# A change to a kernel

A Trainium2 kernel in raw Bass. Each change is traced through the code before it is run; then its result is given, and at the end why.

## The inputs

From the reference program:

~~~python
D_MODEL = 1024
BATCH = 1
SEQ = 256
DEPTH = 1
HEAD_DIM = 64
N_BRANCHES = 4
BRANCH_WIDTH = D_MODEL // 4
A_HEADS = BRANCH_WIDTH // HEAD_DIM
A_PATTERNS = ((128, 1), (512, 4), (2048, 16))
A_BLOCK = 128
B_HEADS = BRANCH_WIDTH // HEAD_DIM
B_LATENT = D_MODEL // 16
IDX_HEADS = 8
IDX_DIM = 32
TOPK_MAX = 256
TOPK_DIV = 4
Q_BLOCK = 128
C_HEADS = 4
C_KEY_DIM = 32
C_VAL_DIM = BRANCH_WIDTH // C_HEADS
C_GATE_RANK = 16
C_GATE_TAU = 16.0
C_CHUNK = 64
D_HEADS = 4
D_HEAD_SIZE = BRANCH_WIDTH // D_HEADS
D_DECAY_RANK = 16
D_ICLR_RANK = 16
D_GATE_RANK = 32
D_GN_EPS = 64e-5
D_IN_WIDTH = 3 * BRANCH_WIDTH + D_DECAY_RANK + D_ICLR_RANK + D_GATE_RANK
RPB_BUCKETS = 32
RPB_MAX_DIST = 2048
RPB_HEADS = A_HEADS + B_HEADS
MOE_GROUPS = 4
MOE_PER_GROUP = 8
MOE_EXPERTS = MOE_GROUPS * MOE_PER_GROUP
MOE_TOPK = 2
MOE_HIDDEN = 256
DN_ALPHA = (2 * DEPTH) ** 0.25
DN_BETA = (8 * DEPTH) ** -0.25
LN_EPS = 1e-5
IN_WIDTH = sum(w for _, w in IN_SPLITS)
DEPTH_2 = 2
GRID_W = 64
def setup_inputs(seed=0):
    out = dict(first_inputs(seed))
    for name, value in second_inputs(seed + 1).items():
        if name != "x":
            out[name + "_2"] = value
    return out
def setup_inputs(seed=0):
    import zlib
    import numpy as np
    out = dict(_drawn_inputs(seed))
    spreads = {}
    factors = {'b_kv_gain': 5.534,
     'c_a_up': 2.863,
     'c_norm_gain': 4.887,
     'd_w2': 4.626,
     'd_a0': 6.289,
     'd_k_k': 8.0,
     'd_k_a': 4.491,
     'd_gn_w': 6.473,
     'd_gn_b': 8.0,
     'ln_b': 3.063,
     'router_g_bias': 8.0,
     'router_e_bias': 7.97,
     'ctx_2': 5.646,
     'l0_q_gain_2': 8.0,
     'l0_k_gain_2': 8.0,
     'l0_rpb_2': 8.0,
     'l0_ln1_b_2': 2.796,
     'l0_conv_b_2': 8.0,
     'l0_ln2_b_2': 2.796,
     'l1_cq_gain_2': 8.0,
     'l1_ckv_gain_2': 8.0,
     'l1_w_uq_2': 5.625,
     'l1_ln1_b_2': 2.926,
     'l1_conv_b_2': 36.273,
     'l1_ln2_b_2': 2.868}
    for name, (base, spread) in spreads.items():
        noise = np.random.default_rng([zlib.crc32(name.encode()), seed]).standard_normal(out[name].shape)
        drawn = base * np.exp(spread * noise) if base else spread * noise
        out[name] = __import__('jax').numpy.asarray(drawn.astype(out[name].dtype))
    for name, factor in factors.items():
        out[name] = (out[name] * factor).astype(out[name].dtype)
    return out
~~~

## The kernel

This version passes the check below. Parts that the changes do not touch are left out, as marked.

~~~python
import math
from contextlib import ExitStack
import numpy as np
import concourse.bass as bass
from concourse import mybir
F32 = mybir.dt.float32
F32R = mybir.dt.float32r
I32 = mybir.dt.int32
ALU = mybir.AluOpType
ACT = mybir.ActivationFunctionType
AX = mybir.AxisListType
P = 128
D = 1024
KC = D // P
S = 256
NBANK = 8
RING = 6
SPLIT_RING = 3
BLOCKS = 8
TILE = BLOCKS * P
NP = 4
NEG = -1e30
HEAD_SCALE = 64 ** -0.5
# ... lines 24 to 27 left out
EXPERTS = 32
# ... lines 29 to 33 left out
FF = 22
HF = FF // 2
ADA = 6 * D
# ... lines 37 to 39 left out
ADA_GROUPS = ADA // 1024
LN_N = {"a": 256, "b": 256, "c": 512, "d": 512, "e": 256, "f": 256}
LN_GAIN = {"a": "ln1", "b": "ln2", "c": "l0ln1", "d": "l0ln2", "e": "l1ln1", "f": "l1ln2"}
LN_NEXT = {"b": (0, 0), "c": (0, 1), "d": (1, 0), "e": (1, 1)}
# ... lines 44 to 46 left out
ADA_BANK, MODS_BANK = 5, 7
# ... lines 48 to 60 left out
IN_BLOCKS = ["small", "dr0", "dr1", "dk0", "dk1", "dv0", "dv1", "iq0", "iq1", "ik", "ckv", "bq0", "bq1", "cq", "ck",
             "cv0", "cv1", "cg0", "cg1", "aq0", "aq1", "ak0", "ak1", "av0", "av1"]
# ... lines 63 to 65 left out
def gates_(m, *ns):
    return [("gate", m, n) for n in ns]
def ada_(n):
    return [("ada",)] * n
NEAR = 5
BESIDE = {
    "lora": ins_("small", "dr0", "dr1", "dk0"),
    "kk": ins_("dk1", "dv0", "dv1"),
    "feat": ins_("iq0", "iq1", "ik", "ckv") + ada_(2),
    "split": ins_("bq0", "bq1") + ada_(2),
    "Z1": ins_("cq") + ada_(1),
# ... lines 77 to 85 left out
for _c in range(NCH):
    for _w in ("X", "U", "Yc"):
        BESIDE[f"{_w}{_c}"] = ada_(1)
# ... lines 89 to 104 stand in the diff
def early_stream():
    items, pair = [], 0
    for work in BESIDE.values():
        for w in work:
            if w[0] == "in":
                items += [("in", IN_BLOCKS.index(n)) for n in (w[1], IN_PAIRS.get(w[1])) if n]
            elif w[0] == "gate":
                items.append(("gate", 4 * w[1] + w[2]))
            else:
                items += [("ada", 2 * pair), ("ada", 2 * pair + 1)]
                pair += 1
    for m in range(KC + 1):
        if m < KC:
            items.append(("branch", m))
# ... lines 119 to 136 stand in the diff
    order = []
# ... lines 138 to 143 left out
def moe_stream():
    order, items = moe_blocks(), []
# ... lines 146 to 161 left out
    at, out = 0, {}
# ... lines 163 to 170 left out
PARAM_ITEMS = [("kv_gain", 1), ("c_a_bias", 1), ("c_norm_gain", 2), ("d_mu", 7), ("d_w0", 2), ("d_a0", 2),
# ... lines 172 to 178 left out
               ("lora", 256), ("w_uv", 256), ("router", 288), ("router_bias", 36), ("rpb_rows", 8)]
# ... lines 180 to 194 stand in the diff
        slot_at[t], earlier[t] = q, held_by.get(q)
# ... lines 196 to 199 left out
    def run_end(t):
        while t < n_tiles and (t in split_at) == ((t - 1) in split_at or t == 0):
            t += 1
# ... lines 203 to 209 stand in the diff
        return end
    def split_in_step(step, n):
        return split_at[early["gate", gate_tiles(step)[n]]] + 1
    with ExitStack() as ctx:
        def sb(name, shape, dtype=F32):
            return ctx.enter_context(nc.sbuf_tensor(name, shape, dtype))
# ... lines 216 to 218 left out
        def sem(name):
            if name not in sems:
                sems[name] = ctx.enter_context(nc.semaphore(name))
            return sems[name]
        ring = sb("ring", [P, RING, TILE])
        w_hi = sb("w_hi", [P, SPLIT_RING, TILE], F32R)
        w_lo = sb("w_lo", [P, SPLIT_RING, TILE], F32R)
        w_extra = nc.alloc_sbuf_tensor_at("w_extra", [P, 6, TILE], F32, offset=nc.sbuf_base - 4 * 2 * SPLIT_RING * TILE)
        con = sb("con", [P, NCONST])
        par = sb("par", [P, NPARAM])
# ... lines 229 to 235 left out
        MOD = sb("MOD", [P, 2, 48, 2])
        SC1 = sb("SC1", [P, 2, 2, 8, 2])
        SV = sb("SV", [P, 96])
# ... lines 239 to 241 left out
        ps = [ctx.enter_context(nc.psum_tensor(f"bank{b}", [P, 512], F32))[:, :] for b in range(NBANK)]
        def c_(name):
            o, n = CONST[name]
            return con[:, o:o + n]
        def p_(name):
            o, n = PARAM[name]
            return par[:, o:o + n]
# ... lines 249 to 286 left out
        cU = Arena(AR, arena_n, a1.at)
# ... lines 288 to 293 stand in the diff
        att1_diag = bA.take(4, P)
        att1_R = bA.take(2, P)
        c_at = bA.at - 2 * P
        bA.at = 8192
# ... lines 298 to 418 left out
        def slot(t):
            q = slot_at[t]
            return ring[:, q, :] if q < RING else BIG[:, (q - RING) * TILE:(q - RING + 1) * TILE]
        def landed_in(eng, t):
            eng.wait_ge(w_ready[slot_at[t]], landed[t])
# ... lines 424 to 427 left out
        w_free = sem("ring_slots_freed")
        w_high = sem("weight_high_parts")
        w_split = sem("weight_tiles_split")
        w_used = sem("split_tiles_used")
# ... lines 432 to 491 left out
        def add(*names):
            plan.extend(names)
# ... lines 494 to 550 left out
        L0_ORDER = [("l0in", m) for m in range(7)] + [("qms", m) for m in range(5)] \
# ... lines 552 to 570 stand in the diff
        add(*att_order("att3"))
        add_before_norm("e", [("l1out", m) for m in range(KC)])
# ... lines 573 to 578 stand in the diff
        job, at, uses = {}, 0, [0] * NBANK
        moe_uses = None
        turn = NBANK
        for name in plan:
# ... lines 583 to 585 left out
            if name == "EIGHT_BANKS":
                turn = NBANK
# ... lines 588 to 594 stand in the diff
                job["mods"] = (MODS_BANK, uses[MODS_BANK])
                continue
            if name == "MOE":
                moe_uses, at = list(uses), 0
# ... lines 599 to 603 left out
        def bank(eng, name):
            b, use = job[name]
            eng.wait_ge(bank_ready[b], use)
            return ps[b]
        def evacuated(eng, name):
            b, use = job[name]
            eng.wait_ge(bank_free[b], use)
        def frees(ins, name):
            ins.then_inc(bank_free[job[name][0]], 1)
# ... lines 613 to 664 left out
        def _(gp_):
            def diagonals(st):
                diag = att1_diag if st == "att1" else att2_diag
                for p in range(len(att_pairs[st])):
                    gp_.wait_ge(sem("att_recip"), before_[st] // 2 + p + 1)
                    if p >= 2:
                        b, use = job[(st, "O", p - 2)]
                        gp_.wait_ge(bank_ready[b], use)
# ... lines 673 to 677 left out
            gp_.dma_start(scr_t5, rows8[0:8, :].unsqueeze(1).broadcast_to([8, 16, 512])).then_inc(sem("t5_rows"), 16)
            gp_.wait_ge(sem("t5_rows"), 16)
# ... lines 680 to 682 left out
            for i in range(2):
# ... lines 684 to 689 stand in the diff
            gp_.dma_start(XC[:, :, S:2 * S], ctxin.rearrange("k p t -> p k t")).then_inc(sem("ctx_in"), 16)
            def z_total(which):
                z, _ = ln_bufs(which)
                acc = lnst[:, 2, 0:LN_N[which]]
                for k in range(1, KC - 2):
                    for m in ((0, 1) if k == 1 else (k,)):
                        gp_.wait_ge(sem("z_written"), LN_AFTER[which] + m + 1)
                    if k > 1:
                        gp_.wait_ge(sem("z_added"), Z_ADDED[which] + k - 1)
                    nc.gpsimd.tensor_tensor(acc, z[:, 0, :] if k == 1 else acc, z[:, k, :], ALU.add)\
                        .then_inc(sem("z_added"), 1)
            def corrected(which):
                z, sq = ln_bufs(which)
                evacuated(gp_, ("delta", which))
                for k in range(3, KC):
                    gp_.wait_ge(sem("z_written" if k == KC - 1 else "centred"),
# ... lines 706 to 718 left out
            for h in range(8):
                for i in range(2):
                    for r in range(2):
# ... lines 722 to 724 left out
                        gp_.dma_start(dst, src).then_inc(sem("na_bias"), 16)
            gp_.wait_ge(sem("moe_table"), 1)
            for k in range(KC):
                evacuated(gp_, ("gx", k))
            for n, b in enumerate(moe_order):
                at = gp_.value_load(i_starts[0:1, b:b + 1], min_val=0, max_val=2 * S)
                if n >= 2:
                    gp_.wait_ge(sem("moe_gu"), n - 1)
                nc.gpsimd.tensor_copy(Xb[:, n % 2, :, :], Xs[:, :, bass.ds(at, SLOTS)]).then_inc(sem("moe_x"), 1)
# ... lines 734 to 741 left out
            z_total("f")
# ... lines 743 to 752 stand in the diff
                    state["at"] += 1
                if use > 1:
                    pe.wait_ge(bank_free[b], use - 1)
                return ps[b]
            def mm(o, lhsT, rhs, start=True, stop=True, done=None, **kw):
                ins = nc.tensor.matmul(o, lhsT, rhs, start=start, stop=stop, **kw)
                note(ins, done)
            def note(ins, done):
                if done is not None:
                    ins.then_inc(bank_ready[job[done][0]], 1)
# ... lines 763 to 768 stand in the diff
                    more = 0
                    if state["pending"] is not None:
                        assert state["pending"][0] is free
                        more = state["pending"][1]
                    state["pending"] = (free, state["held"] + more)
                    state["held"] = 0
            def tile(stage, n):
# ... lines 776 to 782 stand in the diff
                    else:
# ... lines 784 to 808 left out
            def transpose(o, i, ident, done=None):
                note(nc.tensor.transpose(o, i, ident), done)
            ident = c_("ident")
# ... lines 812 to 825 stand in the diff
                    n, q = ada["pair"] // 4, ada["pair"] % 4
                    if q == 0:
                        if n == 0:
                            pe.wait_ge(sem("cond_ready"), 1)
                        open_(("ada", n))
                    b = ps[job[("ada", n)][0]]
                    for odd in range(2):
                        k = 2 * q + odd
                        w = tile("ada", n * KC + k)
                        for half in range(2):
                            r0 = 64 * odd + 32 * half
                            mm(b[r0:r0 + 32, :], cond_st[:, k, :], w[:, half * 512:(half + 1) * 512], q == 0, q == 3,
                               ("ada", n) if k == KC - 1 and half else None, tile_position=(0, r0))
# ... lines 839 to 844 stand in the diff
# ... lines 845 to 877 left out
                    w = tile("l1uk", j // 4)
# ... lines 879 to 949 left out
            def idle_products(o, count):
                for _ in range(count):
                    mm(o[:, 0:S], c_("ones"), c_("causal")[:, 0:S])
            def norm_sums(which):
# ... lines 954 to 970 left out
                           k == KC - 1, ("var", which) if k == KC - 1 and j == 3 else None, tile_position=(0, 32 * j))
# ... lines 972 to 974 left out
                else:
                    late, delta = open_(("late", which)), open_(("delta", which))
                    def late_sum(k):
                        for j in range(4):
                            mm(late[32 * j:32 * j + 32, 0:q], c_("ones")[:, 0:32], z[:, k, j * q:(j + 1) * q],
                               k == KC - 2, k == KC - 1, ("late", which) if k == KC - 1 and j == 3 else None,
                               tile_position=(0, 32 * j))
# ... lines 982 to 991 left out
# ... lines 992 to 999 stand in the diff
                    quarter = c_("heads_c")[:, 64 * j:64 * j + 64]
                    for half in range(2):
# ... lines 1002 to 1018 stand in the diff
            for name, r0, k in (("dw", R_W, 16), ("da", R_A, 16), ("dg", R_G, 32)):
# ... lines 1020 to 1024 left out
            mm(b[:, 0:S], p_("lora")[R_C:R_C + 16, 0:P], small_act[R_C:R_C + 16, :], done="ca",
               tile_position=(96, 0))
# ... lines 1027 to 1183 left out
            pe.wait_ge(sem("c_sq"), 1)
# ... lines 1185 to 1191 stand in the diff
                        b = open_(("br", m, half))
# ... lines 1193 to 1254 left out
                    return tile("moe", tile_at[b, q])
# ... lines 1256 to 1335 left out
                    w = tile("l0in", n)
# ... lines 1337 to 1346 left out
            for k in range(KC):
                w = tile("l0in", 14 + k // 2)
                cs = slice((k % 2) * 512, (k % 2 + 1) * 512)
                for t in range(4):
# ... lines 1351 to 1356 stand in the diff
            for n in range(13, 5, -1):
                evacuated(pe, ("l0in", n))
# ... lines 1359 to 1364 stand in the diff
                b = open_(("l0out", m))
# ... lines 1366 to 1368 left out
            def ffn(l, n):
                x = in_split(n)
                u = [u_hi[:, :, 0:n], u_lo[:, :, 0:n]]
                for half, part in enumerate("AB"):
                    chunks = range(UP_A) if half == 0 else range(UP_A, FF)
                    for j in chunks:
                        names = [(f"l{l}g", j), (f"l{l}v", j)]
                        if j == 0:
                            split_pair(names, f"l{l}upA", 0, x, [open_(nm)[:, 0:n] for nm in names], KC * (2 * l + 1))
# ... lines 1378 to 1383 stand in the diff
                        b = open_((f"l{l}down", half, m))
                        split_linear((f"l{l}down", half, m), f"l{l}down{part}", m * HF, HF, u, b[:, 0:n],
                                     None if m else (sem("ff_split"), l * FF + half * HF))
# ... lines 1387 to 1396 left out
                w = tile("l1uv", hf)
# ... lines 1398 to 1409 left out
                        split_product(b[:, q * S:(q + 1) * S], tile("l1uq", n // BLOCKS), n % BLOCKS, cq_hi[:, k, :],
                                      cq_lo[:, k, :], k == 0, k == 5,
                                      bank_ready[job[("uq", m)][0]] if q and k == 5 else None)
            def query_turned(m):
                b = open_(("qrope", m))
                evacuated(pe, ("uq", m))
# ... lines 1416 to 1421 stand in the diff
                mm(b, c_("ones"), ckv_sq1[:, k, :], k == 0, k == 1, "ckvms1" if k == 1 else None)
# ... lines 1423 to 1462 left out
        def _(act):
            seq = [0]
            chain = sem("act_seq")
            def step(ins, name=None):
                if name is None:
                    seq[0] += 1
                    ins.then_inc(chain, 1)
                    act.wait_ge(chain, seq[0])
                else:
                    counts[name] = counts.get(name, 0) + 1
                    ins.then_inc(sem(name), 1)
                    act.wait_ge(sem(name), counts[name])
# ... lines 1475 to 1482 left out
            def feed_to(end):
                for i in range(fed[0], end):
                    t = split_order[i]
                    landed_in(act, t)
                    if i >= SPLIT_RING:
                        act.wait_ge(w_used, i - SPLIT_RING + 1)
                    f(w_hi[:, i % SPLIT_RING, :], ring[:, t % RING, :], ACT.Copy).then_inc(w_high, 1)
                fed[0] = max(fed[0], end)
            ada_n = [0]
            def ada_out(count):
                for _ in range(count):
# ... lines 1494 to 1499 stand in the diff
                Pb, PT = (att1_P, att1_PT) if st == "att1" else (att2_P, att2_PT)
# ... lines 1501 to 1534 left out
            def layer_norm(which):
# ... lines 1536 to 1565 left out
                if which not in LN_NEXT:
                    name = LN_GAIN[which]
                    for k in range(KC):
                        scaled(k)
                        tell(f(X1[:, k, :], z[:, k, :], ACT.Identity, bias=p_(name + "b")[:, k:k + 1],
# ... lines 1571 to 1576 stand in the diff
                    if k < KC:
# ... lines 1578 to 1580 left out
                        for t in range(n // S):
                            ts = slice(t * S, (t + 1) * S)
                            ins = f(lnst[:, k % 3, ts], z[:, k, ts], ACT.Identity, bias=MOD[:, l, 24 * part + k, t:t + 1],
                                    scale=SC1[:, l, part, k, t:t + 1])
                        tell(ins, "h_raw")
# ... lines 1586 to 1591 stand in the diff
                tell(f(lnst[:, k % 3, S:2 * S], XC[:, k, S:2 * S], ACT.Identity, bias=MOD[:, 0, k, 1:2],
                       scale=SC1[:, 0, 0, k, 1:2]), "ctx_raw")
# ... lines 1594 to 1788 left out
            def load_extra(e):
# ... lines 1790 to 1794 left out
                for part, (q, n) in enumerate(((0, 4), (4, 2))):
                    src = wall[bass.ds(expert * 6 + (moe0 + q), n)].rearrange("k p c -> p k c")
                    act.dma_start(w_extra[:, q:q + n, :], src, cond=needed,
                                  bounds_check="skip_entire_dma").then_inc(extra_ready[part], 16)
            for n in range(MOE_BLOCKS):
                act.wait_ge(sem("moe_gu"), n + 1)
                f(m_h, ps[0][:, 0:P], ACT.Copy).then_inc(sem("moe_h"), 1)
# ... lines 1802 to 1805 left out
                f(m_selT[:, n % 3, :], ps[3][:, 0:S], ACT.Copy).then_inc(sem("moe_selT"), 1)
                if n in extra_after:
# ... lines 1808 to 1814 stand in the diff
            feed("l0in", 0)
            layer_norm("b")
            for n in range(18):
# ... lines 1818 to 1837 left out
# ... lines 1838 to 1845 stand in the diff
                    if norm and m == KC - 1 and n == S:
# ... lines 1847 to 1961 left out
        def _(dve):
# ... lines 1963 to 1979 left out
            def step(ins, name=None):
                if name is None:
                    seq[0] += 1
                    ins.then_inc(chain, 1)
                    dve.wait_ge(chain, seq[0])
                else:
                    counts[name] = counts.get(name, 0) + 1
                    ins.then_inc(sem(name), 1)
                    dve.wait_ge(sem(name), counts[name])
# ... lines 1989 to 2065 left out
                    frees(V.tensor_tensor(lnst[:, 0, 0:q], b[:, 0:q], lnst[:, 1, 0:q], ALU.subtract), ("var", which))
# ... lines 2067 to 2354 left out
            ys_low(3, 3)
# ... lines 2356 to 2379 stand in the diff
                tell(rest(mg_lo[:, m, :], mergedT[:, m, :], mg_hi[:, m, :]), "merged_split")
# ... lines 2381 to 2518 left out
            for n in range(MOE_BLOCKS + 1):
# ... lines 2520 to 2524 left out
                if n:
                    dve.wait_ge(sem("moe_y"), n)
                    V.tensor_copy(m_y, ps[2][:, 0:S]).then_inc(sem("moe_y_out"), 1)
# ... lines 2528 to 2534 stand in the diff
                    context_low(n - CTX_FROM - 1)
# ... lines 2536 to 2560 left out
            for m in range(5):
# ... lines 2562 to 2564 left out
                step(V.tensor_tensor(Q0[:, m, 0:S], Q0[:, m, 0:S], c_("cos64"), ALU.mult))
                step(V.tensor_tensor(Q0[:, m, 0:S], Q0[:, m, 0:S], tq[:, m, 0:S], ALU.add), "q0_roped")
                if m in (1, 3):
# ... lines 2568 to 2573 stand in the diff
                b = bank(dve, ("centre", which))
# ... lines 2575 to 2585 left out
            def residual(name, n, normed, stage=None, norm=None):
                zz, _ = ln_bufs("c" if n == 512 else "e")
# ... lines 2588 to 2609 left out
            def ffn(l, n):
                ns = n // S
# ... lines 2612 to 2615 left out
                for half, part in enumerate("AB"):
# ... lines 2617 to 2622 stand in the diff
                        g = gp[:, j % 2, 0:ns, :]
# ... lines 2624 to 2656 left out
            frees(V.tensor_scalar(lnst[:, 1, :], bank(dve, "ckvms1"), 1.0 / 256, 1e-6, ALU.mult, ALU.add), "ckvms1")
            feed("l1in", 4)
# ... lines 2659 to 2664 stand in the diff
            t = lnst[:, 2, 0:S]
            frees(V.tensor_tensor(t, bank(dve, "krope")[:, 0:S], c_("sinm"), ALU.mult), "krope")
# ... lines 2667 to 2674 left out
            frees(V.tensor_scalar(lnst[:, 0, 0:S], bank(dve, "cqms")[:, 0:S], 1.0 / 768, 1e-6, ALU.mult, ALU.add), "cqms")
# ... lines 2676 to 2691 left out
                    frees(V.scalar_tensor_tensor(lo, bank(dve, ("uq", m)).rearrange(flat2, a=2), MLA_SCALE, hi.bitcast(F32),
                                                 ALU.mult, ALU.subtract), ("uq", m))
# ... lines 2694 to 2721 left out
    half = np.arange(P) // 64
# ... lines 2723 to 2735 left out
    put("cos64", np.tile(co, (2, 1)))
# ... lines 2737 to 2748 left out
    count = ok * ((dist <= 128) * 1 + (dist % 4 == 0) + (dist % 16 == 0))
# ... lines 2750 to 2766 left out
    pick = np.zeros((P, 2, 2))
    for odd in range(2):
        for half in range(2):
# ... lines 2770 to 2773 left out
def lay_out(v):
    f32 = np.float32
    def blocks(w, order="mk"):
        kk, mm = w.shape
        b = w.reshape(kk // P, P, mm // P, P)
        b = b.transpose(2, 0, 1, 3) if order == "mk" else b.transpose(0, 2, 1, 3)
        return b.reshape(-1, P, P)
    def tiles(bl):
        n = -(-len(bl) // BLOCKS)
        if len(bl) < n * BLOCKS:
            bl = np.concatenate([bl, np.zeros((n * BLOCKS - len(bl), P, P), f32)])
        return bl.reshape(n, BLOCKS, P, P).transpose(0, 2, 1, 3).reshape(n, P, TILE)
# ... lines 2786 to 2802 left out
    ada = np.concatenate([v[f"l{l}_w_ada_2"].reshape(KC, P, ADA // 1024, 1024).transpose(2, 0, 1, 3).reshape(-1, P, TILE)
                          for l in range(2)])
    gt = tiles(blocks(cols("gate")).reshape(4, KC, KC, P, P).transpose(1, 0, 2, 3, 4).reshape(-1, P, P))
# ... lines 2806 to 2839 stand in the diff
        a = np.asarray(a, f32)
# ... lines 2841 to 2898 left out
~~~

## The check

Each version is built for the chip and then run in the instruction-level simulator with its race detector on. The run must end, and the outputs must be finite and agree with the reference within bounds. A version can fail by a data race, a semaphore race, a deadlock, NaN or inf, wrong values, a read of memory that it has not written, or a refusal by the build. The simulator fills memory that was never written with NaN and refuses most reads of bytes that still belong to an earlier tile. The race detector takes semaphore waits and drains, with what follows from them, as order. Queue order serves between TensorE's matmuls and transposes, except in the row-tile case below; on another engine it does not order a compute instruction's write after an earlier compute instruction's read, whatever the distance. It also counts as data races, when nothing orders them, two engines on one PSUM bank and 32-partition quadrant, reads included; two matmuls from different row tiles of one tiling mode into one bank and quadrant; and two Pool instructions in which different Q7 cores both read or both write the same 16 partitions, the cores being counted from each operand's start partition. A wait on an engine's compute instruction covers its earlier compute instructions. Most reads of SBUF or PSUM bytes last written under another tensor's name are refused, padding included.

## Change 1, to the kernel above

~~~diff
--- before.py
+++ after.py
@@ -89,16 +89,15 @@
 BESIDE["var"] = gates_(7, 0, 1)
 BESIDE["std"] = ada_(2) + gates_(7, 2, 3)
 for _t in range(8):
-    _g = gates_(6 - _t // 2, 2 * (_t % 2), 2 * (_t % 2) + 1)
-    BESIDE[f"att{_t}"] = ada_(1) + _g[:1] + ada_(1 if _t < NEAR else 0) + _g[1:]
+    BESIDE[f"att{_t}"] = gates_(6 - _t // 2, 2 * (_t % 2), 2 * (_t % 2) + 1)
 for _t in range(8, 11):
-    BESIDE[f"att{_t}"] = ada_(1) + gates_(2, _t - 8)
-BESIDE["c0"] = gates_(2, 3) + ada_(1)
-BESIDE["c1"] = gates_(1, 0, 1) + ada_(2)
-BESIDE["c2"] = gates_(1, 2) + ada_(1)
+    BESIDE[f"att{_t}"] = gates_(2, _t - 8)
+BESIDE["c0"] = gates_(2, 3)
+BESIDE["c1"] = gates_(1, 0, 1)
+BESIDE["c2"] = gates_(1, 2)
 BESIDE["c3"] = gates_(1, 3)
-BESIDE["c4"] = ada_(1) + gates_(0, 0)
-BESIDE["c5"] = ada_(2) + gates_(0, 1) + ada_(2) + gates_(0, 2, 3)
+BESIDE["c4"] = gates_(0, 0)
+BESIDE["c5"] = gates_(0, 1) + ada_(1) + gates_(0, 2, 3)
 def gate_tiles(step):
     return [4 * w[1] + w[2] for w in BESIDE[f"att{step}"] if w[0] == "gate"]
 R_W, R_A, R_G, R_C = 0, 32, 64, 96
@@ -119,18 +118,23 @@
         if m:
             items.append(("out", m - 1))
     return items
+ADA1_AT = {("l0out", 0): (0,), ("l0upA", 3): (1, 2), ("l1in", 3): (3, 4), ("l1upA", 3): (5,)}
+def late_stream():
+    items = []
+    for name, count in (("l0in", 18), ("l0out", 8), ("l0upA", 24), ("l0downA", HF), ("l0upB", 20), ("l0downB", HF),
+                        ("l1in", 9), ("l1uv", 2), ("l1uq", 9), ("l1uk", 2), ("l1out", 8), ("l1upA", 24), ("l1downA", HF),
+                        ("l1upB", 20), ("l1downB", HF)):
+        for n in range(count):
+            items += [("ada1", KC * g + k) for g in ADA1_AT.get((name, n), ()) for k in range(KC)]
+            items.append((name, n))
+    return items
 def stream_plan():
-    order = [("moe", 6 * (EXPERTS - 1))]
-    order += [("l0in", 18), ("l0out", 8), ("l0upA", 24), ("l0downA", HF), ("l0upB", 20), ("l0downB", HF)]
-    order += [("l1in", 9), ("l1uv", 2), ("l1uq", 9), ("l1uk", 2), ("l1out", 8), ("l1upA", 24), ("l1downA", HF), ("l1upB", 20),
-              ("l1downB", HF)]
     early = {item: t for t, item in enumerate(early_stream())}
-    assert len(early) == len(IN_BLOCKS) + 4 * KC + 2 * ADA // P + 2 * KC
-    first, at = {}, len(early)
-    for name, n in order:
-        first[name] = at
-        at += n
-    return early, first, at, dict(order)
+    assert len(early) == len(IN_BLOCKS) + 4 * KC + ADA // P + 2 * KC
+    moe = {("moe", n): len(early) + n for n in range(6 * (EXPERTS - 1))}
+    after = {item: len(early) + len(moe) + i for i, item in enumerate(late_stream())}
+    place = {**early, **moe, **after}
+    return early, place, len(place), after
 SPLIT = ("l0in", "l0out", "l0upA", "l0downA", "l0upB", "l0downB", "l1in", "l1uv", "l1uq", "l1uk", "l1out", "l1upA", "l1downA", "l1upB", "l1downB")
 UP_A = HF + 1
 def moe_blocks():
@@ -180,15 +184,16 @@
 CONST, NCONST = columns(CONST_ITEMS)
 PARAM, NPARAM = columns(PARAM_ITEMS)
 def build(nc, wall, consts, params, xin, ctxin, rpb_pad, out):
-    early, first, n_tiles, stage_tiles = stream_plan()
+    early, place_at, n_tiles, after = stream_plan()
+    first = {stage: t for (stage, n), t in place_at.items() if n == 0}
     def place_of(stage, n):
-        return early[stage, n] if (stage, n) in early else first[stage] + n
+        return place_at[stage, n]
     split_order = [t for item, t in early.items() if item[0] != "ada"]
-    split_order += [first[st] + n for st in SPLIT for n in range(stage_tiles[st])]
+    split_order += [t for item, t in after.items() if item[0] != "ada1"]
     split_at = {t: i for i, t in enumerate(split_order)}
     whole_at = {t: i for i, t in enumerate(t for t in range(n_tiles) if t not in split_at)}
     moe0 = first["moe"]
-    moe1 = moe0 + stage_tiles["moe"]
+    moe1 = moe0 + 6 * (EXPERTS - 1)
     slot_at, earlier, landed, held_by, times = {}, {}, {}, {}, [0] * (RING + FAR)
     for t in range(n_tiles):
         q = moe_slot(t - moe0, moe0) if moe0 <= t < moe1 else t % RING
@@ -203,7 +208,7 @@
         return t
     def split_until(t):
         if t >= moe0:
-            return split_at[min(t + SPLIT_RING, run_end(t + 1)) - 1] + 1
+            return min(split_at[t] + SPLIT_RING, len(split_order))
         end = split_at[t]
         while end < split_at[t] + SPLIT_RING and split_order[end] < min(t + RING, moe0):
             end += 1
@@ -288,6 +293,9 @@
         dF = a1.take(7, S + 1)
         cond_st = Arena(AR, arena_n, arena_n - 32 * KC).take(KC, 32)
         ada_rows = Arena(AR, arena_n, arena_n - 32 * KC - 1024).take(2, 512)
+        cond_late = p_("lora").rearrange("p (k s) -> p k s", k=KC)
+        turns_at = CONST["cos64"][0]
+        rows_late = [c_("buckets"), con[:, turns_at:turns_at + 512]]
         bA = Arena(BIG, 12288)
         bias1 = bA.take(8, 2, S)
         att1_P = bA.take(NP, S)
@@ -552,19 +560,28 @@
             + [("l0in", m) for m in range(7, 14)] + [("rope0", m) for m in range(5)] \
             + [("l0vals", t) for t in range(4)]
         add(*L0_ORDER)
+        add(("ada1", 0))
         add(*att_order("att2"))
+        add(("pick1", 0))
         def add_before_norm(which, names):
             add(*names[:-1], ("centre", which), names[-1])
-            add(("var", which), ("late", which), ("delta", which), ("rs", which))
+            add(("var", which), ("late", which), ("delta", which))
+            add(*[("ada1", g) for g in ADA1_NORM[which][:1]])
+            add(("rs", which))
+        ADA1_NORM = {"c": (1, 2), "d": (3, 4), "e": (5,), "f": ()}
         add_before_norm("c", [("l0out", m) for m in range(KC)])
         for half, chunks in enumerate((range(UP_A), range(UP_A, FF))):
             for j in chunks:
                 add(("l0g", j), ("l0v", j))
+                if j == 0:
+                    add(("ada1", 2))
+                elif j == 1:
+                    add(("pick1", 1), ("pick1", 2))
             if half == 0:
                 add(*[("l0down", half, m) for m in range(KC)])
         add_before_norm("d", [("l0down", 1, m) for m in range(KC)])
-        L1_ORDER = [("l1in", m) for m in range(4)] + ["ckvms1", ("l1in", 4), ("l1in", 5), "krope"] \
-            + [("l1in", m) for m in range(6, 9)] + [("v1", 0, 0), "cqms"] \
+        L1_ORDER = [("l1in", 0), ("l1in", 1), ("ada1", 4), ("l1in", 2), ("l1in", 3), ("pick1", 3), ("pick1", 4)] \
+            + ["ckvms1", ("l1in", 4), ("l1in", 5), "krope"] + [("l1in", m) for m in range(6, 9)] + [("v1", 0, 0), "cqms"] \
             + [("v1", t, hf) for hf in range(2) for t in range(4)][1:] \
             + [("uq", 0), ("uq", 1), ("uq", 2), ("qrope", 0), ("uq", 3), ("qrope", 1), ("uq", 4), ("kT", 0), ("uq", 5)]
         add(*L1_ORDER)
@@ -573,6 +590,8 @@
         for half, chunks in enumerate((range(UP_A), range(UP_A, FF))):
             for j in chunks:
                 add(("l1g", j), ("l1v", j))
+                if j == 1:
+                    add(("pick1", 5))
             if half == 0:
                 add(*[("l1down", half, m) for m in range(KC)])
         add_before_norm("f", [("l1down", 1, m) for m in range(KC)])
@@ -588,7 +607,7 @@
                 continue
             if name == "ALL_BANKS":
                 turn = NBANK - 4
-                for n in range(2 * ADA_GROUPS):
+                for n in range(ADA_GROUPS):
                     uses[ADA_BANK + n % 2] += 1
                     job[("ada", n)] = (ADA_BANK + n % 2, uses[ADA_BANK + n % 2])
                 uses[MODS_BANK] += 1
@@ -684,6 +703,9 @@
                 for a in range(8):
                     src = bass.AP(scr_t5.tensor, 255 - P * i - 16 * a, [[511, 16], [16 * 512, 8], [1, S]])
                     gp_.dma_start(bias1[16 * a:16 * a + 16, :, i, :], src).then_inc(sem("bias1"), 16)
+            gp_.wait_ge(sem("cond_ready"), 1)
+            evacuated(gp_, "ca")
+            nc.gpsimd.tensor_copy(cond_late, cond_st).then_inc(sem("cond_ready"), 1)
             gp_.dma_start(scr_na, bass.AP(rpb_pad.tensor, 0, [[896, 8], [0, CH], [1, 896]])).then_inc(sem("na_rows"), 16)
             diagonals("att1")
             gp_.wait_ge(sem("merged"), KC)
@@ -743,10 +765,10 @@
             corrected("f")
         @block.tensor
         def _(pe):
-            state = {"tile": None, "held": 1, "pending": None, "at": 0}
+            state = {"tile": None, "held": 1, "pending": None, "at": 0, "ada1_done": False, "ada1_pair": 0}
             def open_(name):
                 b, use = job[name]
-                if b < ADA_BANK or name != "mods" and name[0] != "ada":
+                if name != "mods" and name[0] != "ada":
                     while plan[state["at"]] in ("MOE", "ADA_BANKS", "ALL_BANKS", "EIGHT_BANKS"):
                         state["at"] += 1
                     assert plan[state["at"]] == name, (plan[state["at"]], name)
@@ -763,6 +785,9 @@
                 elif state["pending"] is not None:
                     ins.then_inc(*state["pending"])
                     state["pending"] = None
+                elif state["ada1_done"]:
+                    ins.then_inc(w_free, 1)
+                    state["ada1_done"] = False
             def release():
                 if state["held"]:
                     free = w_used if state["tile"] in split_at else w_free
@@ -776,7 +801,7 @@
                 t = place_of(stage, n)
                 if t != state["tile"]:
                     if state["tile"] is not None:
-                        assert t == state["tile"] + 1, (stage, n, state)
+                        assert t == state["tile"] + 1 or split_at[t] == split_at[state["tile"]] + 1, (stage, n, state)
                         release()
                     if t in split_at:
                         pe.wait_ge(w_split, split_at[t] + 1)
@@ -812,14 +837,13 @@
             ada = {"pair": 0, "picked": 0}
             def ada_pick():
                 n = ada["picked"]
-                l, g = n // ADA_GROUPS, n % ADA_GROUPS
                 b = open_("mods") if n == 0 else ps[MODS_BANK]
                 evacuated(pe, ("ada", n))
                 for c in range(4):
-                    o = b[:, 96 * l:96 * l + 96].rearrange("p (g h c s) -> p g h c s", g=ADA_GROUPS, h=2, c=4)
-                    mm(o[:, g, :, c, :], ada_rows[:, n % 2, c * P:(c + 1) * P],
+                    o = b[:, 0:96].rearrange("p (g h c s) -> p g h c s", g=ADA_GROUPS, h=2, c=4)
+                    mm(o[:, n, :, c, :], ada_rows[:, n % 2, c * P:(c + 1) * P],
                        c_("pick").rearrange("p (h s) -> p h s", h=2),
-                       done="mods" if n == 2 * ADA_GROUPS - 1 and c == 3 else None)
+                       done="mods" if n == ADA_GROUPS - 1 and c == 3 else None)
                 ada["picked"] += 1
             def ada_pairs(count):
                 for _ in range(count):
@@ -839,6 +863,32 @@
                     ada["pair"] += 1
                     if q == 2 and n:
                         ada_pick()
+            def ada1_pairs(count):
+                release()
+                for _ in range(count):
+                    g, q = state["ada1_pair"] // 4, state["ada1_pair"] % 4
+                    if q == 0:
+                        open_(("ada1", g))
+                        if g == 0:
+                            pe.wait_ge(sem("cond_ready"), 2)
+                    b = ps[job[("ada1", g)][0]]
+                    for odd in range(2):
+                        k = 2 * q + odd
+                        t = place_of("ada1", KC * g + k)
+                        landed_in(pe, t)
+                        for half in range(2):
+                            r0 = 64 * odd + 32 * half
+                            mm(b[r0:r0 + 32, :], cond_late[:, k, :], slot(t)[:, half * 512:(half + 1) * 512], q == 0, q == 3,
+                               ("ada1", g) if k == KC - 1 and half else None, tile_position=(0, r0))
+                        assert not state["ada1_done"]
+                        state["ada1_done"] = True
+                    state["ada1_pair"] += 1
+            def ada1_pick(g):
+                b = open_(("pick1", g))
+                evacuated(pe, ("ada1", g))
+                for c in range(4):
+                    mm(b[:, 0:16].rearrange("p (h c s) -> p h c s", h=2, c=4)[:, :, c, :], rows_late[g % 2][:, c * P:(c + 1) * P],
+                       c_("pick").rearrange("p (h s) -> p h s", h=2), done=("pick1", g) if c == 3 else None)
             def in_block(name):
                 n = IN_BLOCKS.index(name)
                 if name not in IN_PAIRS:
@@ -992,8 +1042,10 @@
                     squares(KC - 2)
                     squares(KC - 1)
                     late_spread(KC - 1)
+                if which in "cde":
+                    ada1_pairs(1)
                 b = open_(("rs", which))
-                if which in LN_NEXT:
+                if which == "b":
                     idle_products(b, 2)
                 pe.wait_ge(sem("ln_recip"), nth(which) + 1)
                 for j in range(4):
@@ -1002,17 +1054,24 @@
                         mm(b[64 * half:64 * half + 64, j * q:(j + 1) * q], quarter, lnst[:, 0, 0:q], True, True,
                            ("rs", which) if j == 3 and half else None, tile_position=(0, 64 * half))
             def split_pair(names, stage, n0, x, os, ready):
-                idle_products(os[0], 6 if stage in ("l0upA", "l1in") else 4)
+                if stage == "l0in":
+                    idle_products(os[0], 4)
+                else:
+                    ada1_pairs(2 if stage == "l1upA" else 3)
                 other = first[stage] + n0 + 1
                 ws = [tile(stage, n0)]
                 pe.wait_ge(w_split, split_at[other] + 1)
                 ws.append((w_hi[:, split_at[other] % SPLIT_RING, :], w_lo[:, split_at[other] % SPLIT_RING, :]))
                 for k in range(KC):
+                    if k in {"l0in": (), "l1upA": (4,)}.get(stage, (2, 4, 6)):
+                        ada1_pairs(1)
                     pe.wait_ge(sem("h_split"), ready + k + 1)
                     for q in range(2):
                         split_product(os[q], ws[q], k, x[0][:, k, :], x[1][:, k, :], k == 0, k == KC - 1,
                                       bank_ready[job[names[q]][0]] if k == KC - 1 else None)
                 state["tile"], state["held"] = other, 2
+                if stage in ("l0upA", "l1in"):
+                    ada1_pairs(1)
             beside("lora")
             pe.wait_ge(sem("params_in"), 16)
             pe.wait_ge(sem("small_act"), 4)
@@ -1185,7 +1244,7 @@
             mm(b, c_("blockones"), c_sq.rearrange("p a b -> p (a b)"), done="coms")
             beside("c5")
             ada_pick()
-            assert ada["picked"] == 2 * ADA_GROUPS
+            assert ada["picked"] == ADA_GROUPS
             for m in range(KC + 1):
                 if m < KC:
                     for half in range(2):
@@ -1351,6 +1410,7 @@
                     ts = slice(t * P, (t + 1) * P)
                     split_sum(bs[t], (x[0][:, k, ts], x[1][:, k, ts]), (w[0][:, cs], w[1][:, cs]), k == 0,
                               k == KC - 1, bank_ready[job[("l0vals", t)][0]] if k == KC - 1 else None)
+            ada1_pairs(4)
             pe.wait_ge(sem("q0_roped"), 5)
             for t in range(4):
                 evacuated(pe, ("l0vals", t))
@@ -1359,6 +1419,7 @@
             evacuated(pe, ("l0in", 5))
             pe.wait_ge(sem("na_masked"), 8)
             attention("att2")
+            ada1_pick(0)
             for m in range(KC):
                 if m == KC - 1:
                     centre("c")
@@ -1378,6 +1439,9 @@
                             continue
                         for q, nm in enumerate(names):
                             split_linear(nm, f"l{l}up{part}", (j - chunks[0]) * 16 + q * KC, KC, x, open_(nm)[:, 0:n])
+                        if j == 1:
+                            for g in (5,) if l else (1, 2):
+                                ada1_pick(g)
                     for m in range(KC):
                         if half and m == KC - 1:
                             centre("df"[l])
@@ -1416,6 +1480,8 @@
                 mm(b, c_("rot"), qr[:, 2 * m:2 * m + 2, :].rearrange("p a b -> p (a b)"), done=("qrope", m))
             down_block(2)
             down_block(3)
+            for g in (3, 4):
+                ada1_pick(g)
             b = open_("ckvms1")
             pe.wait_ge(sem("latent_sq"), 1)
             for k in range(2):
@@ -1494,6 +1560,10 @@
                     n = ada_n[0]
                     frees(f(ada_rows[:, n % 2, :], bank(act, ("ada", n)), ACT.Copy), ("ada", n))
                     ada_n[0] += 1
+            def ada1_out(g):
+                if g >= 2:
+                    evacuated(act, ("pick1", g - 2))
+                frees(f(rows_late[g % 2], bank(act, ("ada1", g)), ACT.Copy), ("ada1", g))
             def attention(st, y_hi=None):
                 pairs, per = att_pairs[st], att_tiles[st]
                 n = len(pairs)
@@ -1571,6 +1641,8 @@
                                scale=p_(name + "g")[:, k:k + 1]), "ln_out")
                     return
                 l, part = LN_NEXT[which]
+                if l:
+                    act.wait_ge(sem("mods"), 3 + part)
                 done = KC * (2 * l + part)
                 hi, _ = in_split(512 if which == "b" else n)
                 for k in range(KC + 1):
@@ -1586,6 +1658,8 @@
                     if k:
                         act.wait_ge(sem("h_raw"), done + k)
                         tell(f(hi[:, k - 1, 0:n], lnst[:, (k - 1) % 3, 0:n], ACT.Copy), "h_high")
+                for g in {"c": (1, 2), "d": (3, 4), "e": (5,)}.get(which, ()):
+                    ada1_out(g)
             def context_high(k):
                 if k >= 3:
                     act.wait_ge(sem("ctx_split"), k - 2)
@@ -1808,7 +1882,7 @@
                     load_extra(extra_after[n])
                 if n == CTX_FROM:
                     act.wait_ge(sem("ctx_in"), 16)
-                    act.wait_ge(sem("mods"), 4)
+                    act.wait_ge(sem("mods"), 2)
                 if CTX_FROM <= n < CTX_FROM + KC:
                     context_high(n - CTX_FROM)
             act.wait_ge(sem("moe_y"), MOE_BLOCKS)
@@ -1838,8 +1912,11 @@
                 if n < 5:
                     evacuated(act, ("l0in", n))
                     tell(f(tq2[:, n, :], Q0[:, n, :], ACT.Square), "q0_sq")
+            ada1_out(0)
             attention("att2", y0_hi)
             def gated(name, l, n, stage=None, norm=None):
+                if l:
+                    evacuated(act, ("pick1", 2 if stage is None else 5))
                 for m in range(KC):
                     if norm and m == 4:
                         f(SV[0:1, 58:59], SV[0:1, EPS5:EPS5 + 1], ACT.Sqrt)
@@ -2356,24 +2433,27 @@
             beside("c5")
             ys_low(2, 4)
             b = bank(dve, "mods")
-            for l in range(2):
-                o, n = PARAM[f"bada{l}"]
-                ins = V.tensor_tensor(MOD[:, l, :, :], b[:, 96 * l:96 * l + 96].rearrange("p (m s) -> p m s", s=2),
-                                      par[:, o:o + n].unsqueeze(2).broadcast_to([P, 48, 2]), ALU.add)
-            frees(ins, "mods")
-            def modulation():
-                evacuated(dve, "mods")
-                for l in range(2):
-                    for q, g in enumerate((8, 32)):
-                        step(V.tensor_scalar(SC1[:, l, q, :, :], MOD[:, l, g:g + 8, :], 1.0, None, ALU.add))
-                for which, (l, q) in LN_NEXT.items():
-                    ns = 1 if which == "b" else 2
-                    gain, shift = p_(LN_GAIN[which] + "g"), p_(LN_GAIN[which] + "b")
-                    scale, add_ = SC1[:, l, q, :, 0:ns], MOD[:, l, 24 * q:24 * q + KC, 0:ns]
-                    part = SV[:, 64:64 + KC * ns].rearrange("p (k s) -> p k s", s=ns)
-                    step(V.tensor_tensor(part, scale, shift.unsqueeze(2).broadcast_to([P, KC, ns]), ALU.mult))
-                    step(V.tensor_tensor(add_, add_, part, ALU.add))
-                    step(V.tensor_tensor(scale, scale, gain.unsqueeze(2).broadcast_to([P, KC, ns]), ALU.mult), "mods")
+            frees(V.tensor_tensor(MOD[:, 0, :, :], b[:, 0:96].rearrange("p (m s) -> p m s", s=2),
+                                  p_("bada0").unsqueeze(2).broadcast_to([P, 48, 2]), ALU.add), "mods")
+            def modulation(which):
+                l, q = LN_NEXT[which]
+                g = 24 * q + 8
+                step(V.tensor_scalar(SC1[:, l, q, :, :], MOD[:, l, g:g + 8, :], 1.0, None, ALU.add))
+                ns = 1 if which == "b" else 2
+                gain, shift = p_(LN_GAIN[which] + "g"), p_(LN_GAIN[which] + "b")
+                scale, add_ = SC1[:, l, q, :, 0:ns], MOD[:, l, 24 * q:24 * q + KC, 0:ns]
+                part = SV[:, 64:64 + KC * ns].rearrange("p (k s) -> p k s", s=ns)
+                step(V.tensor_tensor(part, scale, shift.unsqueeze(2).broadcast_to([P, KC, ns]), ALU.mult))
+                step(V.tensor_tensor(add_, add_, part, ALU.add))
+                step(V.tensor_tensor(scale, scale, gain.unsqueeze(2).broadcast_to([P, KC, ns]), ALU.mult), "mods")
+            def ada1_mods(g):
+                b = bank(dve, ("pick1", g))
+                frees(V.tensor_tensor(MOD[:, 1, 8 * g:8 * g + 8, :], b[:, 0:16].rearrange("p (m s) -> p m s", s=2),
+                                      p_("bada1")[:, 8 * g:8 * g + 8].unsqueeze(2).broadcast_to([P, KC, 2]), ALU.add),
+                      ("pick1", g))
+                evacuated(dve, ("pick1", g))
+                if g in (1, 4):
+                    modulation("d" if g == 1 else "e")
             z, _ = ln_bufs("a")
             def merged_low(m):
                 dve.wait_ge(sem("merged_high"), m + 1)
@@ -2528,7 +2608,9 @@
                 if n + 2 < MOE_BLOCKS:
                     selection(n + 2)
                 if n == 2:
-                    modulation()
+                    evacuated(dve, "mods")
+                    modulation("b")
+                    modulation("c")
                 if n == CTX_FROM + 1:
                     dve.wait_ge(w_free, whole_at[last_in_far] + 1)
                 if CTX_FROM + 1 <= n < CTX_FROM + 1 + KC:
@@ -2568,6 +2650,7 @@
                     feed("l0in", 14 + m // 2)
             feed("l0in", 17)
             attention("att2", y0_hi, y0_lo)
+            ada1_mods(0)
             def centring(which, first_part):
                 n = LN_N[which]
                 z, _ = ln_bufs(which)
@@ -2617,6 +2700,9 @@
                     chunks = range(UP_A) if half == 0 else range(UP_A, FF)
                     for j in chunks:
                         feed(f"l{l}up{part}", 2 * (j - chunks[0]))
+                        if j == 3:
+                            for g in (5,) if l else (1, 2):
+                                ada1_mods(g)
                         evacuated(dve, (f"l{l}g", j))
                         if j >= 2:
                             dve.wait_ge(sem("ff_silu"), l * FF + j - 1)
@@ -2659,6 +2745,8 @@
             dve.wait_ge(sem("latent_rms"), 1)
             step(V.reciprocal(lnst[:, 1, :], lnst[:, 1, :]))
             feed("l1in", 5)
+            for g in (3, 4):
+                ada1_mods(g)
             for k in range(2):
                 tell(V.scalar_tensor_tensor(ckv1[:, k, :], ckv1[:, k, :], p_("ckv_gain")[:, k:k + 1], lnst[:, 1, :],
                                             ALU.mult, ALU.mult), "latent_normed")
@@ -2806,34 +2894,36 @@
     br = np.stack([blocks(v["w_branch"][0, n]).reshape(KC, 2, P, P) for n in range(4)])
     br = tiles(br.transpose(1, 0, 2, 3, 4).reshape(-1, P, P))
     early = {"in": w1, "ada": ada, "gate": gt, "branch": br, "out": tiles(blocks(v["w_out"][0], "km"))}
-    parts = [np.stack([early[stage][n] for stage, n in early_stream()])]
+    first_part = np.stack([early[stage][n] for stage, n in early_stream()])
     moe = {"gate": v["moe_w_gate"][0], "up": v["moe_w_up"][0], "down": v["moe_w_down"][0]}
     gu = np.stack([moe["gate"].reshape(EXPERTS, 4, 2, P, 256), moe["up"].reshape(EXPERTS, 4, 2, P, 256)], 4)
     gu = gu.transpose(0, 1, 3, 2, 4, 5).reshape(EXPERTS, 4, P, TILE)
-    parts.append(np.concatenate([gu, moe["down"].reshape(EXPERTS, 2, P, TILE)], 1).reshape(-1, P, TILE))
+    experts = np.concatenate([gu, moe["down"].reshape(EXPERTS, 2, P, TILE)], 1).reshape(-1, P, TILE)
+    after = {"ada1": ada[ADA // P:]}
     w = v["l0_w_in_2"]
     qa = w[:, 0:512].reshape(D, 2, 4, 64).transpose(0, 2, 1, 3).reshape(D, 512)
-    parts.append(tiles(blocks(np.concatenate([qa, w[:, 512:1792]], 1))))
-    parts.append(w[:, 1792:].reshape(4, 2, P, 512).transpose(0, 2, 1, 3).reshape(4, P, TILE))
+    after["l0in"] = np.concatenate([tiles(blocks(np.concatenate([qa, w[:, 512:1792]], 1))),
+                                    w[:, 1792:].reshape(4, 2, P, 512).transpose(0, 2, 1, 3).reshape(4, P, TILE)])
     w = v["l0_w_out_2"]
     wa = w[0:512].reshape(2, 4, 64, D).transpose(1, 0, 2, 3).reshape(512, D)
-    parts.append(tiles(blocks(np.concatenate([wa, w[512:]], 0))))
+    after["l0out"] = tiles(blocks(np.concatenate([wa, w[512:]], 0)))
     def ff(l):
         up = tiles(blocks(v[f"l{l}_w_up_2"]).reshape(2, FF, KC, P, P).transpose(1, 0, 2, 3, 4).reshape(-1, P, P))
         down = v[f"l{l}_w_down_2"]
-        return [up[:2 * UP_A], tiles(blocks(down[:HF * P])), up[2 * UP_A:], tiles(blocks(down[HF * P:]))]
-    parts += ff(0)
+        after[f"l{l}upA"], after[f"l{l}downA"] = up[:2 * UP_A], tiles(blocks(down[:HF * P]))
+        after[f"l{l}upB"], after[f"l{l}downB"] = up[2 * UP_A:], tiles(blocks(down[HF * P:]))
+    ff(0)
+    ff(1)
     w = v["l1_w_in_2"]
     krp = np.tile(w[:, 1024:1056], (1, 4))
-    parts.append(tiles(blocks(np.concatenate([w[:, 768:1024], krp, w[:, 0:768]], 1))))
+    after["l1in"] = tiles(blocks(np.concatenate([w[:, 768:1024], krp, w[:, 0:768]], 1)))
     uq = v["l1_w_uq_2"].reshape(768, 16, 96)
     ukv = v["l1_w_ukv_2"].reshape(2, P, 2, 8, 2, 64)
-    uk, uv = [ukv[:, :, :, :, which, :].transpose(2, 1, 0, 3, 4).reshape(2, P, TILE) for which in (0, 1)]
-    parts += [uv, tiles(blocks(np.concatenate([uq[:, :, 64:].reshape(768, 512), uq[:, :, :64].reshape(768, 1024)], 1))), uk]
-    parts.append(tiles(blocks(v["l1_w_out_2"])))
-    parts += ff(1)
-    wall = np.concatenate(parts)
-    assert wall.shape[0] == stream_plan()[2] + 6, (wall.shape, stream_plan()[2], [x.shape[0] for x in parts])
+    after["l1uk"], after["l1uv"] = [ukv[:, :, :, :, which, :].transpose(2, 1, 0, 3, 4).reshape(2, P, TILE) for which in (0, 1)]
+    after["l1uq"] = tiles(blocks(np.concatenate([uq[:, :, 64:].reshape(768, 512), uq[:, :, :64].reshape(768, 1024)], 1)))
+    after["l1out"] = tiles(blocks(v["l1_w_out_2"]))
+    wall = np.concatenate([first_part, experts, np.stack([after[stage][n] for stage, n in late_stream()])])
+    assert wall.shape[0] == stream_plan()[2] + 6, (wall.shape, stream_plan()[2])
     par = np.zeros((P, NPARAM), f32)
     def put(name, a, r0=0):
         o, n = PARAM[name]
~~~

### Trace

1. Hunks in order.
 - `BESIDE`: layer 1's modulation work leaves the attention and `c` entries. `gates_` order is kept.
 - `ADA1_AT`, `late_stream`, `stream_plan`: 48 `ada1` tiles are interleaved into the late weight stream.
 - `build` head, `split_until`: index tables and the feed limit.
 - `cond_late` over `lora`; `rows_late` over `buckets` and 512 columns from `cos64`.
 - Plan: `("ada1", g)` and `("pick1", g)` join the bank rotation; early `ada` has `ADA_GROUPS` groups.
 - Pool: a copy into `cond_late`, raising `cond_ready` to 2.
 - PE: `ada1_done`, a looser `tile` assert, `ada1_pairs`, `ada1_pick`, calls in `norm_sums` and `split_pair`.
 - ACT: `ada1_out`, new `mods` and `pick1` waits.
 - DVE: `modulation(which)`, `ada1_mods`.
 - `lay_out`: the same order on the host side.

2. Work count. `BESIDE` shows only part of the remaining `ada_` entries, and the two asserts (`len(early)` and `ada["picked"] == ADA_GROUPS`) check the sum. The host stack and the device tables both use `late_stream()`, so their order agrees.

3. Pair counts per group of four.
 - Group 0: `ada1_pairs(4)` in l0in.
 - Group 1: one in norm "c", three at the head of `split_pair` for `l0upA`.
 - Group 2: k = 2, 4, 6 and one after.
 - Groups 3 and 4: the same with norm "d" and `l1in`.
 - Group 5: one in norm "e", two, then k = 4.
 - The plan opens `("ada1", 2)` after l0g0 and l0v0, which is where k = 2 opens it. It opens `("ada1", 4)` after l1in 0 and 1. The order agrees.

4. `cond_late`: is `lora` still being read? The Pool waits `evacuated(gp_, "ca")`, whose matmul is the last printed reader. A wait on a TensorE matmul covers its earlier ones, and the `dw`, `da` and `dg` products precede "ca". Sizes match: 8 × 32 = 256 columns. PE waits `cond_ready` 2 before group 0. The Pool increment follows its own wait for 1, so the two increments are ordered.

5. `rows_late`: `ada1_out(g)` for g ≥ 2 waits for `("pick1", g - 2)` to be evacuated, which follows the product that reads those rows. The table at `cos64` is first overwritten by g = 1, after norm "c", well after the l0 rope. What follows `cos64` in `CONST_ITEMS` is left out. `ada1_pick` writes 16 disjoint columns in four start-and-stop products, with nothing accumulating, so cleared bits do no harm.

6. `w_free` from the `ada1` tiles. Each tile sets `ada1_done`, and the next matmul with no `done` and no pending increment adds 1. In a new pair the first matmul takes a pending `w_used` and the second takes the old `ada1_done`; both belong to an even k and carry no `done`. The assert therefore holds.

7. `release()` at the head of `ada1_pairs`. At norm "c", `state["tile"]` is the last l0out tile and its products are already issued, so a `release()` there is correct. At `ada1_pairs(3)` in `split_pair`, `held` is 0 and nothing happens.

8. The calls inside the k loop are different. `ws = [tile(stage, n0)]` has just taken U0 (`l0upA` tile 0). The assignment in `tile` is left out, but `release` sets `held` to 0 and every later tile must be released once, so `tile` must leave `held` at 1. At k = 2, `ada1_pairs(1)` runs `release()`: `state["pending"] = (w_used, 1)`, `held` = 0. The next `ada1` matmul increments `w_used` for U0, although `split_product(os[q], ws[q], k, ...)` reads U0 for k = 2 to 7.

9. The count afterwards. k = 4 and 6 release nothing. Then `state["tile"], state["held"] = other, 2` and `ada1_pairs(1)` release 2. Two tiles, U0 and U1, have given three increments. The old code gave two. From here `w_used` stands one above the truth for good, and `l1in` (at k = 2) and `l1upA` (at k = 4) each add another.

10. Does the early release itself harm U0? U3 shares U0's place in the split ring. U3 lies behind sixteen `ada1` tiles, and ACT issues its split only after `ada1_out(2)`, if the feed stands after `layer_norm` as the plan suggests. `ada1_out(2)` waits for group 2, whose last pair follows U0's last product. That first window is probably closed by accident.

11. Does the excess harm later tiles? Let U0 be index s. ACT writes `w_hi[:, i % SPLIT_RING, :]` after `act.wait_ge(w_used, i - SPLIT_RING + 1)`. For U6, i = s + 6, so it asks for s + 4, meant as "U3 released". With one extra, s + 4 is reached when U2 is released, and that increment rides on one of U3's first matmuls. U6 goes into U3's place while the remaining U3 products still read it.

12. Can another wait save it? U2 holds l0g1 and U3 holds l0v1. With `feed(..., 2 * j)` and three tiles ahead, j = 2 reaches U6. Before it, SiLU work needs l0g1, which comes from U2; the value product l0v1 is a bank that DVE evacuates. The ACT body is left out, so one spot could be covered by accident. The same false count guards every later tile: the rest of `l0upA`, 11 tiles of `l0downA`, `l0upB`, `l0downB`, and everything in layer 1, where the excess reaches three, the whole `SPLIT_RING`. At that excess, the wait for tile i asks only that the tile six before it be released. Incidental bank waits cannot cover all of these. The Trainium skill says engines run in parallel and synchronise only through semaphores, so ACT's write and PE's read are then unordered.

13. Deadlock: could ACT sit in `ada1_out(1)` while A3 to A5 need U0 to U2 split? That depends on whether `feed("l0upA", 0)` stands before norm "c" on ACT; the lines are left out. "b" shows `feed` placed before `layer_norm`, which would avoid the cycle.

14. Weighing. The certain fault is the premature and surplus `w_used` increment in the k loop of `split_pair`. It lets ACT, and DVE for `w_lo`, overwrite split weights that PE still reads. The forecast is a data race reported by the detector in layer 0's feed-forward; a hang in the ACT ordering ranks second, wrong values third.

Verdict before the run: it fails with a data race (chance of passing: 7 in 100).

### Result

The version failed with a data race.

~~~text
RaceCondition: Single-core race (core 0)
WRITE(w_hi) without proper synchronization with prior op READ(w_hi) which is PE instruction #6531, but this WRITE is only synchronized with PE instructions through #6529.
Prior Instruction I-10807 :  PE Matmult out=[dt.float32@bank3_set:[[512, 128], [1, 512]]] in=[dt.float32r@BIG_f32r_51_set+8192:[[12288, 128], [1, 512]], dt.float32r@w_hi_set:[[3072, 128], [1, 128]]] start_tensor_calc=False stop_tensor_calc=False tile_size=(128, 128) tile_position=(0, 0) 
Current Instruction I-18496 : ACT Activation wait:S[split_tiles_used]>=103 out=[dt.float32r@w_hi_set:[[3072, 128], [1, 1024]]] in=[dt.float32@ring_set+3072:[[6144, 128], [1, 1024]], 0, 1, 0] func=ActivationFunctionType.Copy  update:S[weight_high_parts]++1
~~~

## Trying a fix

Steps 8, 9 and 11 found it. `l0upA` tile 0 has split index 99, so the ACT write waiting for `split_tiles_used` >= 103 is tile 6, index 105. The surplus release orders it only through PE #6529, before the read of `w_hi` in #6531.

~~~diff
--- before.py
+++ after.py
@@ -1061,4 +1061,5 @@
                 other = first[stage] + n0 + 1
                 ws = [tile(stage, n0)]
+                state["held"] = 0
                 pe.wait_ge(w_split, split_at[other] + 1)
                 ws.append((w_hi[:, split_at[other] % SPLIT_RING, :], w_lo[:, split_at[other] % SPLIT_RING, :]))
~~~

With `held` at 0, `release()` inside the k loop does nothing; the closing assignment still sets 2, so the pair gives two increments in `l0upA`, `l1in` and `l1upA`. The stricter count could expose a missing release, but U3's wait is met by the first matmul after the pair. The larger risk is a fault in later code that this run never reached, such as a constant under `rows_late` still in use. Chance of passing: 70 in 100.

The patched version passed the check.

The pass confirms that the surplus increments were the fault and that no second one showed behind them; the patched version was not run on a chip. It cures the fault: `release()` does nothing in the k loop, and U0 and U1 are released once, after their last products. It adds no wait and gives up none of the change. Another place to mend is `ada1_pairs` itself: take `release()` out of it, and call `release()` before it only where the held tile is finished, as in `norm_sums` and after the closing assignment in `split_pair`.

## Why change 1 failed

A `w_used` increment must follow the last product that reads its tile, and each split tile gives exactly one, because ACT's wait is a bare count. That rule is the code's own. Before the change, `idle_products` stood at the head of `split_pair` and released nothing. A chip would be exposed too: the Trainium skill's architecture page says engines synchronise only through semaphores and calls unsynchronised access to the same memory a real hazard.

The trace in hindsight. The forecast of the trace was right. Step 8 decided it, and steps 9 and 11, which hold, predicted the kind of pair that was reported: U6's write against U3's reads.

Step 8 inferred left-out lines of `tile`; steps 10, 12 and 13 leaned on left-out ACT code. Step 11 passed over U5, whose wait for s + 3 is met, with one increment too many, once U0 and U1 are released and before U2 is read. SiLU's need for l0g1 likely covers it. The patched version answers step 13's doubt: no hang there.

To carry over. When a helper that releases a ring slot is called from new places, check at each call whether the held tile's products are all issued, and count the increments per tile against the writer's wait.
